# A change to a kernel

A Trainium2 kernel in Tile. Each change is traced through the code before it is run; then its result is given, and at the end why.

## The inputs

From the reference program:

~~~python
D_MODEL = 1024
BATCH = 1
SEQ = 256
DEPTH = 2
HEAD_DIM = 64
NSA_HEADS = 6
NSA_KV_GROUPS = 2
NSA_REP = NSA_HEADS // NSA_KV_GROUPS
N_BRANCH = 3
CMP_LEN = 32
CMP_STRIDE = 16
CMP_HIDDEN = 2 * HEAD_DIM
SEL_BLOCK = 64
SEL_TOP_N = 16
WINDOW = 512
NSA_Q_BLOCK = 32
MLA_HEADS = 5
MLA_Q_RANK = 256
MLA_KV_RANK = 128
MLA_NOPE_DIM = 64
MLA_ROPE_DIM = 32
MLA_V_DIM = 64
ATTN_Q_BLOCK = 128
RET_HEADS = 5
RET_CHUNK = 128
ROPE_THETA = 500000.0
PARTIAL_ROPE_DIM = HEAD_DIM // 4
RET_THETA = 10000.0
D_FF = 4 * D_MODEL
NORM_EPS = 1e-6
NEG_INF = -1e30
FORCE_SCORE = 1e9
NSA_Q_W = NSA_HEADS * HEAD_DIM
NSA_KV_W = NSA_KV_GROUPS * HEAD_DIM
NSA_GATE_W = NSA_HEADS * N_BRANCH
MLA_OUT_W = MLA_HEADS * MLA_V_DIM
RET_W = RET_HEADS * HEAD_DIM
MIX_WIDTH = NSA_Q_W + MLA_OUT_W + RET_W
IN_SIZES = (NSA_Q_W, NSA_KV_W, NSA_KV_W, NSA_KV_W, NSA_KV_W, NSA_KV_W, NSA_KV_W, NSA_GATE_W,
            MLA_Q_RANK, MLA_KV_RANK, MLA_ROPE_DIM, RET_W, RET_W, RET_W, RET_W)
CONV_K = 3
def setup_inputs(seed=0):
    out = dict(first_inputs(seed))
    for name, value in second_inputs(seed + 1).items():
        if name != "x":
            out[name + "_2"] = value
    return out
def setup_inputs(seed=0):
    import zlib
    import numpy as np
    out = dict(_drawn_inputs(seed))
    spreads = {}
    factors = {'cmp_pos_k': 8.0,
     'mla_q_norm': 8.0,
     'mla_kv_norm': 8.0,
     'ret_gn_gain': 6.011,
     'pool_scale_2': 3.314,
     'q_norm_w_2': 8.0,
     'k_norm_w_2': 8.0}
    for name, (base, spread) in spreads.items():
        noise = np.random.default_rng([zlib.crc32(name.encode()), seed]).standard_normal(out[name].shape)
        drawn = base * np.exp(spread * noise) if base else spread * noise
        out[name] = __import__('jax').numpy.asarray(drawn.astype(out[name].dtype))
    for name, factor in factors.items():
        out[name] = (out[name] * factor).astype(out[name].dtype)
    return out
~~~

## The kernel

This version passes the check below. Parts that the changes do not touch are left out, as marked.

~~~python
import math
from contextlib import ExitStack
import numpy as np
import concourse.bass as bass
import concourse.tile as tile
from concourse import mybir
F32 = mybir.dt.float32
F32R = mybir.dt.float32r
BF16 = mybir.dt.bfloat16
I32 = mybir.dt.int32
AF = mybir.ActivationFunctionType
OP = mybir.AluOpType
AX = mybir.AxisListType
D = 1024
S = 256
L = 2
KD = D // 128
FF1 = 4096
FF2 = 2816
EPS = 1e-6
HD = 64
ROPE = {"p": (0, 8), "m": (8, 16), "r": (24, 32), "q": (56, 8)}
NF = 64
def _in_cols():
    off = np.cumsum([0, 384, 128, 128, 128, 128, 128, 128, 18, 256, 128, 32, 320, 320, 320, 320])
    (nsa_q, k_cmp, v_cmp, k_slc, v_slc, k_win, v_win, gate, cq, ckv, kpe, rq, rk, rv, rg) = [
        np.arange(a, b) for a, b in zip(off[:-1], off[1:])]
    q = nsa_q.reshape(2, 3, 64).transpose(1, 0, 2).ravel()
    g = gate.reshape(2, 3, 3).transpose(2, 1, 0).ravel()
    chunks = {
        "nq": q,
        "nk": np.concatenate([k_slc, k_win, k_cmp]),
        "nv": np.concatenate([v_slc, v_win, v_cmp]),
        "mla": np.concatenate([cq, ckv, kpe, g]),
        "rq": rq, "rk": rk, "rv": rv, "rg": rg,
    }
    return chunks
IN1 = _in_cols()
def _in2_cols():
    c = {}
    c["pool"] = np.arange(0, 256)
    u, b, cc = np.arange(256, 512), np.arange(512, 768), np.arange(768, 1024)
    c["cv0"] = np.concatenate([u[:128], cc[:128]])
    c["cv1"] = np.concatenate([u[128:], cc[128:]])
    c["cb"] = b
    for i, n in enumerate("qkv"):
        c["a" + n] = np.arange(1024 + 512 * i, 1024 + 512 * (i + 1))
    g = 2560 + np.arange(3072).reshape(3, 8, 128)
    for m in range(0, 8, 2):
        for b in range(3):
            c[f"g{m}{b}"] = np.concatenate([g[b, m], g[b, m + 1]])
    return c
IN2 = _in2_cols()
def _blk(W, cols=None):
    if cols is not None:
        W = W[:, cols]
    K, N = W.shape
    return W.reshape(K // 128, 128, N)
def _slabs(name, K, n, kstep, nstep):
    out = []
    for c0 in range(0, n, nstep):
        for k0 in range(0, K // 128, kstep):
            out.append((name, k0, min(kstep, K // 128 - k0), c0, min(nstep, n - c0)))
    return out
def plan1():
    p = []
    for n in IN1:
        w = len(IN1[n])
        p += _slabs(n, D, w, 8 if w <= 256 else 4, w)
    p += _slabs("w_out", D, D, 2, D)
    p += _slabs("w_up", D, FF1, 8, 256)
    p += _slabs("w_down", FF1, D, 2, D)
    return p
def plan2():
    p = []
    for n in IN2:
        w = len(IN2[n])
        p += _slabs(n, D, w, 8 if w <= 256 else 4, w)
    p += _slabs("p", D, D, 8, 256)
    p += _slabs("w_out", D, D, 2, D)
    p += _slabs("gu", D, 2 * FF2, 8, 256)
    p += _slabs("w_down", FF2, D, 2, D)
    p += _slabs("ada", D, 6 * D, 4, 512)
    return p
def offsets(plan):
    o, at = {}, 0
    for s in plan:
        o[s] = at
        at += s[2] * 128 * s[4]
    return o, at
def pack(plan, mats):
    o, total = offsets(plan)
    out = np.empty(total, np.float32)
    for s in plan:
        name, k0, kk, c0, n = s
        a = mats[name][k0:k0 + kk, :, c0:c0 + n].transpose(1, 0, 2)
        out[o[s]:o[s] + a.size] = a.ravel()
    return out
def consts():
    c = {}
    c["ident"] = np.eye(128, dtype=np.float32)
    i = np.arange(128)
    c["mask"] = np.where(i[None, :] <= i[:, None], 0.0, -1e30).astype(np.float32)
# ... lines 104 to 116 left out
    bm = np.zeros((128, 2))
# ... lines 118 to 126 left out
    inv.append(np.power(np.float32(500000.0), -e, dtype=np.float32))
    c["inv"] = np.broadcast_to(np.concatenate(inv)[None], (128, 64))
    rc = np.zeros((128, 2, 256))
    for tt in range(2):
# ... lines 131 to 137 left out
def _cat(parts):
    o, at = {}, 0
    for k, v in parts.items():
        o[k] = (at, v.shape[1])
        at += v.shape[1]
    return np.ascontiguousarray(np.concatenate(list(parts.values()), axis=1)), o
def _fm(v):
    return np.ascontiguousarray(v.reshape(-1, 128).T)
def _rows(v):
    return np.broadcast_to(v.reshape(1, -1), (128, v.size))
SMALL1 = {"ln1": 8, "ln2": 8, "pos": 32, "w2": 128, "qn": 2, "kvn": 1}
SMALL2 = {"n1": 8, "n2": 8, "b": 48, "pw": 128, "ps": 2, "cw": 6, "qn": 64, "kn": 64}
def _soff(spec):
    o, at = {}, 0
    for k, n in spec.items():
        o[k] = (at, n)
        at += n
    return o, at
def host(inputs):
    I = {k: np.asarray(v) for k, v in inputs.items()}
    A = {}
# ... lines 159 to 163 left out
    A["c"] = _fm(I["c_2"].reshape(-1))
    out_rows = np.concatenate([np.arange(384).reshape(2, 3, 64).transpose(1, 0, 2).ravel(), np.arange(384, 1024)])
    for l in range(L):
        m = {}
# ... lines 168 to 172 left out
        A[f"w1_{l}"] = pack(plan1(), m)
        A[f"cw1_{l}"] = np.concatenate([I["cmp_w1_" + s][l].reshape(16, 128, 128).transpose(1, 0, 2).reshape(128, -1)
                                        for s in "kv"], axis=1)
        uq = _blk(I["mla_w_uq"][l]).transpose(1, 0, 2).reshape(128, -1)
        ukv = I["mla_w_ukv"][l].reshape(128, 5, 2, 64).transpose(0, 2, 1, 3).reshape(128, -1)
        A[f"mw_{l}"] = np.concatenate([uq, ukv], axis=1)
        sm = {
            "ln1": _fm(I["ln1_gain"][l]), "ln2": _fm(I["ln2_gain"][l]),
            "pos": np.concatenate([I["cmp_pos_" + s][l].reshape(16, 128).T for s in "kv"], axis=1),
            "w2": np.concatenate([I["cmp_w2_" + s][l] for s in "kv"], axis=1),
            "qn": _fm(I["mla_q_norm"][l]), "kvn": _fm(I["mla_kv_norm"][l]),
        }
        A[f"s1_{l}"], _ = _cat(sm)
        A[f"gn_{l}"] = I["ret_gn_gain"][l].reshape(1, 320)
        m = {}
        for n in IN2:
            m[n] = _blk(I["w_in_2"][l], IN2[n])
        m["p"] = _blk(np.concatenate([I["p_pool_2"][l], I["p_conv_2"][l], I["p_attn_2"][l]], axis=0))
        m["w_out"] = _blk(I["w_out_2"][l])
        gu = np.concatenate([I["w_gate_2"][l].reshape(D, -1, 1, 128), I["w_up_2"][l].reshape(D, -1, 1, 128)], axis=2)
        m["gu"] = _blk(gu.reshape(D, -1))
        m["w_down"] = _blk(I["w_down_2"][l])
# ... lines 195 to 197 left out
        cw = I["conv_w_2"][l].reshape(3, 2, 128).transpose(2, 1, 0).reshape(128, -1)
        sm = {
            "n1": _fm(I["norm1_w_2"][l]), "n2": _fm(I["norm2_w_2"][l]), "b": _fm(I["b_ada_2"][l]),
            "pw": pw, "ps": _fm(I["pool_scale_2"][l]), "cw": cw,
            "qn": _rows(I["q_norm_w_2"][l]), "kn": _rows(I["k_norm_w_2"][l]),
        }
        A[f"s2_{l}"], _ = _cat(sm)
        A[f"b2_{l}"] = I["b_ada_2"][l].reshape(1, 6 * D)
    return {k: np.ascontiguousarray(v) for k, v in A.items()}
class Net:
    def __init__(self, tc, ctx, A, out, dump=None):
        self.tc, self.nc, self.A, self.out = tc, tc.nc, A, out
        self.dump = dump or {}
        pool = lambda n, b, **k: ctx.enter_context(tc.tile_pool(name=n, bufs=b, **k))
        self.cp = pool("cp", 1)
        self.raw = pool("raw", 4)
        self.wp = pool("wp", 3)
        self.ap = pool("ap", 2)
        self.wk = pool("wk", 2)
        self.sm = pool("sm", 2)
        self.ps = pool("ps", 1, space=bass.MemoryType.PSUM)
        self.plans = {1: offsets(plan1())[0], 2: offsets(plan2())[0]}
    def c(self, shape, name):
        return self.wk.tile(shape, F32, name=name, tag="c", bufs=7)
    def big_const(self, k):
        a, n = self.o_cst[k]
        t = self.cp.tile([128, n], F32, name=k, tag="bigc")
        self.nc.sync.dma_start(t, self.A["cst"][:, a:a + n])
        return t
    def bank(self, tag):
        return self.ps.tile([128, 512], F32, name="ps_" + tag, tag=tag, bufs={"g": 4, "s": 3, "p": 1}[tag])
    def fetch(self, name, off, row, n):
        a = self.A[name]
        t = self.raw.tile([128, 2048], F32, name="raw")
        self.nc.sync.dma_start(t[:, :n], bass.AP(tensor=a.tensor, offset=a.offset + off, ap=[[row, 128], [1, n]]))
        return t
    def slab(self, b, l, key, split=True):
        name, k0, kk, c0, n = key
        raw = self.fetch(f"w{b}_{l}", self.plans[b][key], kk * n, kk * n)
        if not split:
            return raw[:, :kk * n].rearrange("p (k n) -> p k n", k=kk)
        hi = self.wp.tile([128, 2048], F32R, name="hi")
        lo = self.wp.tile([128, 2048], F32R, name="lo")
        self.split_sb(raw[:, :kk * n], hi[:, :kk * n], lo[:, :kk * n])
        v = lambda t: t[:, :kk * n].rearrange("p (k n) -> p k n", k=kk)
        return v(hi), v(lo)
    def split_sb(self, src, hi, lo):
        self.nc.scalar.activation(hi, src, AF.Copy)
        self.nc.vector.tensor_tensor(lo, src, hi.bitcast(F32), op=OP.subtract)
    def split_ps(self, ps, hi, lo, scale=None):
        if scale is None:
            self.nc.scalar.activation(hi, ps, AF.Copy)
            self.nc.vector.tensor_tensor(lo, ps, hi.bitcast(F32), op=OP.subtract)
        else:
            self.nc.scalar.activation(hi, ps, AF.Copy, scale=scale)
            self.nc.vector.scalar_tensor_tensor(lo, ps, scale, hi.bitcast(F32), op0=OP.mult, op1=OP.subtract)
    def mm3(self, out, l, r, start, stop):
        mm = self.nc.tensor.matmul
        mm(out, l[0], r[0], start=start, stop=False, skip_group_check=True)
        mm(out, l[0], r[1], start=False, stop=False, skip_group_check=True)
        mm(out, l[1], r[0], start=False, stop=stop, skip_group_check=True)
    def mm(self, out, l, r, start=True, stop=True):
        self.nc.tensor.matmul(out, l, r, start=start, stop=stop, skip_group_check=True)
    def pair(self, name, bufs=None):
        return [self.ap.tile([128, KD, S], F32R, name=name + s, tag="act" + s, bufs=bufs) for s in "hl"]
    def rsqrt(self, ms, n, scale, name):
        nc = self.nc
        v = self.sm.tile([128, 16], F32, name="rs_v")[:, :n]
        i = self.sm.tile([128, 16], I32, name="rs_i")[:, :n]
        y = self.sm.tile([128, 16], F32, name=name, bufs=4)[:, :n]
        a = self.sm.tile([128, 16], F32, name="rs_a")[:, :n]
        nc.vector.tensor_scalar(v, ms, scale, EPS, op0=OP.mult, op1=OP.add)
        nc.vector.tensor_scalar(i, v.bitcast(I32), 1, None, op0=OP.logical_shift_right)
        nc.vector.tensor_scalar(y.bitcast(I32), i, -1.0, 1597463007.0, op0=OP.mult, op1=OP.add)
        nc.vector.tensor_scalar(v, v, -0.5, None, op0=OP.mult)
        for _ in range(3):
            if n == 1:
                nc.vector.scalar_tensor_tensor(a, y, v, y, op0=OP.mult, op1=OP.mult)
            else:
                nc.vector.tensor_tensor(a, y, y, op=OP.mult)
                nc.vector.tensor_tensor(a, a, v, op=OP.mult)
            nc.vector.scalar_tensor_tensor(y, a, 1.5, y, op0=OP.add, op1=OP.mult)
        return y
    def rope(self, x, kind, t, nh, eng=None):
        e = eng or self.nc.vector
        off, nf = ROPE[kind]
        T = self.T
# ... lines 285 to 288 left out
        bv = b.rearrange("p (h two f) -> p h two f", h=nh, two=2)
        cc = T[:, t, None, 0:2, off:off + nf].to_broadcast([128, nh, 2, nf])
        ns = T[:, t, None, 2, off:off + nf].to_broadcast([128, nh, nf])
        s = T[:, t, None, 3, off:off + nf].to_broadcast([128, nh, nf])
        e.tensor_tensor(av, xv, cc, op=OP.mult)
        e.tensor_tensor(bv[:, :, 0], xv[:, :, 1], ns, op=OP.mult)
        e.tensor_tensor(bv[:, :, 1], xv[:, :, 0], s, op=OP.mult)
        e.tensor_tensor(xv, av, bv, op=OP.add)
    def setup(self):
        nc, A, cp = self.nc, self.A, self.cp
        self.x = cp.tile([128, 2, D], F32, name="x")
# ... lines 300 to 305 left out
        keep = cp.tile([128, split], F32, name="cst")
        at = o["decay"][0]
# ... lines 308 to 312 left out
        def C(k):
            a, n = o[k]
            return keep[:, a:a + n] if a < split else once[:, a - split:a - split + n]
        self.ident = C("ident")
        self.cneg = C("cneg").rearrange("p (t n) -> p t n", t=2)
        self.cok = C("cok").rearrange("p (t n) -> p t n", t=2)
        self.bm = C("bm")
        inv = C("inv")
        self.identb = cp.tile([128, 128], BF16, name="identb")
        self.maskb = cp.tile([128, 128], BF16, name="maskb")
        nc.vector.tensor_copy(self.identb, self.ident)
        nc.vector.tensor_copy(self.maskb, C("mask"))
        self.ones = cp.tile([128, 128], F32, name="ones")
        nc.vector.memset(self.ones, 1.0)
        posi = cp.tile([128, 2, 2], I32, name="posi")
# ... lines 328 to 330 left out
        pos = cp.tile([128, 2, 2], F32, name="posf")
        nc.vector.tensor_copy(pos, posi)
        wk = self.wk
        ang = wk.tile([128, 2, NF], F32, name="su0", tag="c", bufs=7)
        r = wk.tile([128, 2, NF], F32, name="su1", tag="c", bufs=7)
        k = wk.tile([128, 2, NF], F32, name="su2", tag="c", bufs=7)
# ... lines 337 to 349 left out
        pi = 3.1415925
        nc.vector.tensor_scalar(r, r, -pi, pi, op0=OP.max, op1=OP.min)
        self.T = cp.tile([128, 2, 4, NF], F32, name="T")
# ... lines 353 to 361 left out
        for l in range(L):
            for lst, nm, oo, nn in ((self.s1, "s1", o1, n1), (self.s2, "s2", o2, n2)):
                t = cp.tile([128, nn], F32, name=f"{nm}_{l}")
                nc.sync.dma_start(t, A[f"{nm}_{l}"])
                lst.append({k: t[:, a:a + n] for k, (a, n) in oo.items()})
        cv = cp.tile([128, 8], F32, name="cv")
        ct = cp.tile([128, 8], F32, name="ct")
        self.csil = cp.tile([128, 8], F32, name="csil")
        nc.sync.dma_start(cv, A["c"])
        nc.scalar.activation(ct, cv, AF.Tanh, scale=0.5)
        nc.vector.scalar_tensor_tensor(ct, ct, 1.0, cv, op0=OP.add, op1=OP.mult)
        nc.vector.tensor_scalar(self.csil, ct, 0.5, None, op0=OP.mult)
        self.kcb = cp.tile([128, 2, 16], F32, name="kcb")
        nc.vector.memset(self.kcb, 0.0)
        self.hid = cp.tile([128, 4, 2, 16], F32, name="hid")
        nc.vector.memset(self.hid, 0.0)
    def sumsq(self, t):
        ss = self.sm.tile([128, 2], F32, name="ss")
        junk = self.c([128, 512], "junk")
        for c in range(2):
            self.nc.scalar.activation(junk, self.x[:, t, c * 512:(c + 1) * 512], AF.Square, accum_out=ss[:, c:c + 1])
        s = self.sm.tile([128, 1], F32, name="ss1")
        self.nc.vector.tensor_tensor(s, ss[:, 0:1], ss[:, 1:2], op=OP.add)
        return s
    def rstd(self, t, name):
        return self.rsqrt(self.sumsq(t), 1, 1.0 / D, name)
    def raw_T(self, h, gain, t):
        nc = self.nc
        for c in range(2):
            p = self.bank("s").rearrange("p (k n) -> p k n", k=4)
            for k in range(4):
                nc.tensor.transpose(p[:, k], self.x[:, t, (c * 4 + k) * 128:(c * 4 + k + 1) * 128], self.ident)
            for k in range(4):
                kk = c * 4 + k
                sl = slice(t * 128, (t + 1) * 128)
                self.split_ps(p[:, k], h[0][:, kk, sl], h[1][:, kk, sl], scale=gain[:, kk:kk + 1])
    def mod_T(self, h, a, sh, rs, t):
        nc = self.nc
        xs = self.wk.tile([128, D], F32, name="xs", tag="qkT", bufs=1)
# ... lines 401 to 413 left out
    def gemm_tok(self, b, l, name, h, post):
        keys = [k for k in self.plans[b] if k[0] == name]
        n = keys[0][4]
        W = [(k, self.slab(b, l, k)) for k in keys]
        for t in range(2):
            p = self.bank("g")
            sl = slice(t * 128, (t + 1) * 128)
            for key, w in W:
                for k in range(key[2]):
                    kk = key[1] + k
                    self.mm3(p[:, :n], (h[0][:, kk, sl], h[1][:, kk, sl]), (w[0][:, k], w[1][:, k]),
                             kk == 0, kk == KD - 1)
            post(t, p)
    def gemm_feat(self, w, h, cols, out, start=True, stop=True):
        for k in range(KD):
            self.mm3(out, (w[0][:, k, cols], w[1][:, k, cols]), (h[0][:, k], h[1][:, k]), start and k == 0,
                     stop and k == KD - 1)
    def acc_tok(self):
        return [[self.bank("g") for _ in range(2)] for _ in range(2)]
    def down(self, acc, parts, first, last):
        for t in range(2):
            sl = slice(t * 128, (t + 1) * 128)
            for c in range(2):
                for i, (h, w) in enumerate(parts):
                    for k in range(2):
                        self.mm3(acc[t][c], (h[0][:, k, sl], h[1][:, k, sl]),
                                 (w[0][:, k, c * 512:(c + 1) * 512], w[1][:, k, c * 512:(c + 1) * 512]),
                                 first and i == 0 and k == 0, last and i == len(parts) - 1 and k == 1)
    def attn(self, units, O, gate=None, first=True, last=True, scale=None):
        nc = self.nc
        nu = len(units)
        nm = self.sm.tile([128, 2, 3], F32, name="nm")
        su = self.sm.tile([128, 2, 2], F32, name="su")
        P = self.wk.tile([128, 2, 384], F32, name="P", bufs=2)
        sc = []
        for u, (q, k, v, row) in enumerate(units):
            p = self.bank("s")
            self.mm(p[:, 0:128], q[:, 0:128], k[:, 0:128], True, False)
            self.mm(p[:, 0:128], self.identb, self.maskb, False, True)
            self.mm(p[:, 128:384], q[:, 128:256], k, True, False)
            self.mm(p[:, 256:384], self.identb, self.maskb, False, True)
            nc.vector.tensor_reduce(nm[:, u], p[:, 0:384].rearrange("p (b n) -> p b n", b=3), axis=AX.X, op=OP.max,
                                    negate=True)
            sc.append(p)
        nc.vector.tensor_tensor(nm[:, :nu, 1], nm[:, :nu, 1], nm[:, :nu, 2], op=OP.min)
        for u, p in enumerate(sc):
            nc.scalar.activation(P[:, u, 0:128], p[:, 0:128], AF.Exp, bias=nm[:, u, 0:1], accum_out=su[:, 0, u:u + 1])
            nc.scalar.activation(P[:, u, 128:384], p[:, 128:384], AF.Exp, bias=nm[:, u, 1:2],
                                 accum_out=su[:, 1, u:u + 1])
        r = self.sm.tile([128, 2, 2], F32, name="rr")
        nc.vector.tensor_scalar(r[:, :, :nu], su[:, :, :nu], 1e-30, None, op0=OP.max)
        nc.vector.reciprocal(r[:, :, :nu], r[:, :, :nu])
        if gate is not None:
            nc.vector.tensor_tensor(r[:, :, :nu], r[:, :, :nu], gate, op=OP.mult)
        for u, (q, k, v, row) in enumerate(units):
            nc.vector.tensor_scalar(P[:, u, 0:128], P[:, u, 0:128], r[:, 0, u:u + 1], None, op0=OP.mult)
            nc.vector.tensor_scalar(P[:, u, 128:384], P[:, u, 128:384], r[:, 1, u:u + 1], None, op0=OP.mult)
            pt = self.bank("p")
            for j in range(3):
                nc.tensor.transpose(pt[:, j * 128:(j + 1) * 128], P[:, u, j * 128:(j + 1) * 128], self.ident)
            PT = self.wk.tile([128, 384], F32, name="PT", bufs=2)
            nc.scalar.activation(PT, pt[:, :384], AF.Copy)
            self.mm(O[row:row + 64, 0:256], v[0], PT[:, 0:256], first, False)
            self.mm(O[row:row + 64, 128:256], v[1], PT[:, 256:384], False, last)
    def mod_begin(self, l):
        cp = self.cp
        m = {
            "fm": cp.tile([128, 32], F32, name=f"modfm{l}"),
            "g1": cp.tile([128, D], F32, name="g1b", tag="g1b"),
            "g2": cp.tile([128, D], F32, name="g2b", tag="g2b"),
        }
        return m
    def mod_chunk(self, l, m, ch):
# ... lines 487 to 489 left out
        for half in range(2):
            w = self.slab(2, l, ("ada", half * 4, 4, ch * 512, 512), split=False)
            for k in range(4):
                kk = half * 4 + k
                cs = self.csil[:, kk:kk + 1]
                if kk == 0:
                    nc.vector.tensor_scalar(acc, w[:, k], cs, None, op0=OP.mult)
                else:
                    nc.vector.scalar_tensor_tensor(acc, w[:, k], cs, acc, op0=OP.mult, op1=OP.add)
        p = self.bank("p")
        if piece in (2, 5):
            dst = m["g1" if piece == 2 else "g2"][:, c0:c0 + 512]
            a = self.A[f"b2_{l}"]
            nc.sync.dma_start(dst, bass.AP(tensor=a.tensor, offset=a.offset + ch * 512, ap=[[0, 128], [1, 512]]))
            self.mm(p, self.ones, acc)
            nc.vector.tensor_tensor(dst, p, dst, op=OP.add)
        else:
            for j in range(4):
                self.mm(p[:, j:j + 1], acc[:, j * 128:(j + 1) * 128], self.ones[:, 0:1])
            i = {0: 0, 1: 1, 3: 2, 4: 3}[piece] * 8 + c0 // 128
            nc.vector.tensor_tensor(m["fm"][:, i:i + 4], p[:, 0:4], self.s2[l]["b"][:, ch * 4:ch * 4 + 4], op=OP.add)
    def mod_end(self, l, m):
        nc = self.nc
        s = self.s2[l]
        a = self.cp.tile([128, 2, 8], F32, name=f"moda{l}")
        fm = m["fm"].rearrange("p (i k) -> p i k", i=4)
        for i, n in ((0, "n1"), (1, "n2")):
            nc.vector.scalar_tensor_tensor(a[:, i], fm[:, 2 * i + 1], 1.0, s[n], op0=OP.add, op1=OP.mult)
        m["a1"], m["a2"], m["sh1"], m["sh2"] = a[:, 0], a[:, 1], fm[:, 0], fm[:, 2]
    def layer1(self, l, fill):
        nc, wk, s = self.nc, self.wk, self.s1[l]
        x = self.x
        h = self.pair("h")
        rs = []
        for t in range(2):
            self.raw_T(h, s["ln1"], t)
            rs.append(self.rstd(t, "rst"))
        mix = self.pair("mix")
        ts = lambda t: slice(t * 128, (t + 1) * 128)
        qkT = wk.tile([128, 5, S], F32, name="qkT", bufs=1)
        qT, kT = qkT[:, 0:3], qkT[:, 3:5]
        nv = wk.tile([128, 2, 256], F32, name="nv", bufs=1)
        X = [self.c([128, 2, 128], f"X{kv}") for kv in range(2)]
        G = wk.tile([128, 2, 18], F32, name="G", bufs=1)
        def post_nq(t, p):
            a = self.c([128, 384], "nq")
            nc.scalar.activation(a, p[:, :384], AF.Copy, scale=rs[t])
            self.rope(a.rearrange("p (h d) -> p h d", d=HD)[:, :, 0:16], "p", t, 6)
            pt = self.bank("p").rearrange("p (k n) -> p k n", k=4)
            for j in range(3):
                nc.tensor.transpose(pt[:, j], a[:, j * 128:(j + 1) * 128], self.ident)
            nc.scalar.activation(qT[:, :, ts(t)], pt[:, 0:3], AF.Copy, scale=0.125)
        def pairs_T(a, kv, t):
            pt = self.bank("p").rearrange("p (k n) -> p k n", k=4)
            two = self.c([128, 2, 2, 64], "two")
            av = a.rearrange("p (g d) -> p g d", g=2)
            for z in range(2):
                nc.gpsimd.tensor_copy(two[:, :, z], av)
            for g in range(2):
                nc.tensor.transpose(pt[:, g], two[:, g].rearrange("p z d -> p (z d)"), self.ident)
            for lp in range(2):
                pr = slice(lp * 64, lp * 64 + 64)
                src = pt[pr, 0:2].rearrange("p g (m two) -> p g m two", two=2)[:, :, :, lp]
                (nc.vector.tensor_copy if lp else nc.scalar.copy)(X[kv][pr, :, t * 64:(t + 1) * 64], src)
        def post_nk(t, p):
            a = self.c([128, 384], "nk")
            nc.scalar.activation(a, p[:, :384], AF.Copy, scale=rs[t])
            self.rope(a.rearrange("p (h d) -> p h d", d=HD)[:, :, 0:16], "p", t, 6)
            pt = self.bank("p").rearrange("p (k n) -> p k n", k=4)
            for j in range(2):
                nc.tensor.transpose(pt[:, j], a[:, j * 128:(j + 1) * 128], self.ident)
            nc.vector.tensor_copy(kT[:, :, ts(t)], pt[:, 0:2])
            pairs_T(a[:, 256:384], 0, t)
        def post_nv(t, p):
            nc.scalar.activation(nv[:, t], p[:, :256], AF.Copy, scale=rs[t])
            a = self.c([128, 128], "vcmp")
            nc.scalar.activation(a, p[:, 256:384], AF.Copy, scale=rs[t])
            pairs_T(a, 1, t)
        self.gemm_tok(1, l, "nq", h, post_nq)
        self.gemm_tok(1, l, "nk", h, post_nk)
        self.gemm_tok(1, l, "nv", h, post_nv)
        mqT = wk.tile([96, 5, S], F32, name="mqT", bufs=1)
        mkT = wk.tile([96, 5, S], F32, name="mkT", bufs=1)
        mv = wk.tile([128, 2, 320], F32, name="mv", bufs=1)
        mw = self.fetch(f"mw_{l}", 0, 1600, 1600)
        uq = mw[:, :960].rearrange("p (k n) -> p k n", k=2)
        ukv = mw[:, 960:1600]
        def post_mla(t, p):
            a = self.c([128, 434], "mla")
            nc.scalar.activation(a, p[:, :434], AF.Copy, scale=rs[t])
            nc.scalar.activation(G[:, t], a[:, 416:434], AF.Tanh, scale=0.5)
            nc.vector.tensor_scalar(G[:, t], G[:, t], 0.5, 0.5, op0=OP.mult, op1=OP.add)
            ms = self.sm.tile([128, 2], F32, name="mss")
            junk = self.c([128, 512], "junk")
            nc.scalar.activation(junk[:, :256], a[:, 0:256], AF.Square, accum_out=ms[:, 0:1])
            nc.scalar.activation(junk[:, 256:384], a[:, 256:384], AF.Square, accum_out=ms[:, 1:2])
            nc.vector.tensor_scalar(ms[:, 0:1], ms[:, 0:1], 0.5, None, op0=OP.mult)
            r = self.rsqrt(ms, 2, 1.0 / 128, "mrs")
            rq = self.sm.tile([128, 1], F32, name="mrq")
            nc.vector.tensor_scalar(rq, r[:, 0:1], 96.0 ** -0.5, None, op0=OP.mult)
            self.rope(a[:, None, 384:416], "m", t, 1)
            pt = self.bank("p").rearrange("p (k n) -> p k n", k=4)
            cT = self.c([128, 3, 128], "cT")
            for j in range(3):
                nc.tensor.transpose(pt[:, j], a[:, j * 128:(j + 1) * 128], self.ident)
                gain = s["qn"][:, j:j + 1] if j < 2 else s["kvn"]
                nc.scalar.activation(cT[:, j], pt[:, j], AF.Copy, scale=gain)
            q = self.c([128, 5, 96], "mq")
            pq = self.bank("s")
            for j in range(2):
                self.mm(pq[:, :480], cT[:, j], uq[:, j], j == 0, j == 1)
            nc.scalar.activation(q, pq[:, :480].rearrange("p (h d) -> p h d", h=5), AF.Copy, scale=rq)
            self.rope(q[:, :, 64:96], "m", t, 5)
            k = self.c([128, 5, 96], "mk")
            pk = self.bank("s")
            self.mm(pk[:, :320], cT[:, 2], ukv[:, 0:320])
            nc.scalar.activation(k[:, :, 0:64], pk[:, :320].rearrange("p (h d) -> p h d", h=5), AF.Copy,
                                 scale=r[:, 1:2])
            nc.gpsimd.tensor_copy(k[:, :, 64:96], a[:, None, 384:416].to_broadcast([128, 5, 32]))
            pv = self.bank("s")
            self.mm(pv[:, :320], cT[:, 2], ukv[:, 320:640])
            nc.vector.tensor_scalar(mv[:, t], pv[:, :320], r[:, 1:2], None, op0=OP.mult)
            for src, dst in ((q, mqT), (k, mkT)):
                for h0 in (0, 3):
                    n = min(3, 5 - h0)
                    pt = self.bank("p").rearrange("p (k n) -> p k n", k=4)
                    for j in range(n):
                        nc.tensor.transpose(pt[:96, j], src[:, h0 + j], self.ident)
                    nc.vector.tensor_copy(dst[:, h0:h0 + n, ts(t)], pt[:96, 0:n])
        self.gemm_tok(1, l, "mla", h, post_mla)
        hp = self.bank("s")
        for kv in range(2):
            cw = self.fetch(f"cw1_{l}", kv * 2048, 4096, 2048).rearrange("p (j n) -> p j n", j=16)
            XX = self.c([128, 2, 2, 128], "XX")
            for z in range(2):
                at = (kv * 2 + z) * 8
                pos = s["pos"][:, None, at:at + 8].to_broadcast([128, 32, 8])
                nc.vector.tensor_tensor(XX[:, z].rearrange("p g (n j) -> p (g n) j", j=8),
                                        X[kv].rearrange("p g (n j) -> p (g n) j", j=8), pos, op=OP.add)
            for j in range(16):
                z, jj = divmod(j, 8)
                rhs = XX[:, z].rearrange("p g (n j) -> p g n j", j=8)[:, :, z:z + 15, jj]
                self.mm(hp[:, kv * 32:kv * 32 + 30], cw[:, j], rhs, j == 0, j == 15)
        g0 = self.c([128, 2, 2, 15], "ge0")
        g1 = self.c([128, 2, 2, 15], "ge1")
        hv = hp[:, 0:64].rearrange("p (kv n) -> p kv n", kv=2)[:, :, 0:30].rearrange("p kv (g n) -> p kv g n", g=2)
        for kv in range(2):
            nc.scalar.copy(g0[:, kv], hv[:, kv])
        nc.vector.tensor_tensor(g1, g0, g0, op=OP.mult)
        nc.vector.tensor_scalar(g1, g1, 0.044715, 1.0, op0=OP.mult, op1=OP.add)
        nc.vector.tensor_tensor(g1, g1, g0, op=OP.mult)
        nc.scalar.activation(g1, g1, AF.Tanh, scale=math.sqrt(2 / math.pi))
        nc.vector.tensor_scalar(g1, g1, 0.5, 0.5, op0=OP.mult, op1=OP.add)
        for kv in range(2):
            nc.vector.tensor_tensor(self.hid[:, kv, :, 0:15], g1[:, kv], g0[:, kv], op=OP.mult)
        nc.vector.tensor_copy(self.hid[:, 2:4], self.hid[:, None, 1].to_broadcast([128, 2, 2, 16]))
        kp = self.bank("p")
        for g in range(2):
# ... lines 648 to 650 left out
        vcb = self.c([96, 2, 64], "vcb")
        for g in range(2):
            nc.vector.tensor_scalar(vcb[:, g], kp[0:96, 64:128], self.bm[0:96, g:g + 1], None, op0=OP.mult)
        sp = self.bank("s")
        for t in range(2):
            for r in range(3):
                at = (t * 3 + r) * 32
                self.mm(sp[:, at:at + 32], qT[:, r, ts(t)], self.kcb.rearrange("p g n -> p (g n)"))
        sc = self.c([128, 2, 6, 16], "sc")
        mx = self.sm.tile([128, 2, 6], F32, name="cmx")
        for t in range(2):
            nc.vector.tensor_tensor(sc[:, t], sp[:, t * 96:(t + 1) * 96].rearrange("p (h n) -> p h n", h=6),
                                    self.cneg[:, t, None].to_broadcast([128, 6, 16]), op=OP.add)
        nc.vector.tensor_reduce(mx, sc, axis=AX.X, op=OP.max)
        scf, mxf = sc.rearrange("p t h n -> p (t h) n"), mx.rearrange("p t h -> p (t h)")
        bc = lambda a: a[:, :, None].to_broadcast([128, 12, 16])
        nc.vector.tensor_tensor(scf, scf, bc(mxf), op=OP.subtract)
        nc.scalar.activation(sc, sc, AF.Exp)
        for t in range(2):
            nc.vector.tensor_tensor(sc[:, t], sc[:, t], self.cok[:, t, None].to_broadcast([128, 6, 16]), op=OP.mult)
        nc.vector.tensor_reduce(mx, sc, axis=AX.X, op=OP.add)
        nc.vector.tensor_scalar(mx, mx, 1e-30, None, op0=OP.max)
        nc.vector.reciprocal(mx, mx)
        nc.vector.tensor_tensor(mx, mx, G[:, :, 0:6], op=OP.mult)
        nc.vector.tensor_tensor(scf, scf, bc(mxf), op=OP.mult)
        pt = self.bank("p")
        for t in range(2):
            nc.tensor.transpose(pt[0:96, ts(t)], sc[:, t].rearrange("p h n -> p (h n)"), self.ident)
        pcT = self.c([96, S], "pcT")
        nc.scalar.copy(pcT, pt[0:96, 0:S])
        vcf = vcb.rearrange("p g d -> p (g d)")
        for r in range(3):
            O = self.bank("s")
            self.mm(O[:, 0:S], vcf[r * 32:(r + 1) * 32, :], pcT[r * 32:(r + 1) * 32], True, False)
            for br in range(2):
                units = []
                for g in range(2):
                    v = [nv[:, t, br * 128 + g * 64:br * 128 + g * 64 + 64] for t in range(2)]
                    units.append((qT[g * 64:(g + 1) * 64, r], kT[g * 64:(g + 1) * 64, br], v, g * 64))
                at = (br + 1) * 6 + r * 2
                self.attn(units, O, gate=G[:, :, at:at + 2], first=False, last=br == 1)
            self.split_ps(O[:, 0:S], mix[0][:, r], mix[1][:, r])
        for h0 in (0, 2, 4):
            O = self.bank("s")
            n = min(2, 5 - h0)
            units = []
            for u in range(n):
                hh = h0 + u
                v = [mv[:, t, hh * 64:(hh + 1) * 64] for t in range(2)]
                units.append((mqT[:, hh], mkT[:, hh], v, u * 64))
            self.attn(units, O)
            pr = slice(0, n * 64)
            self.split_ps(O[pr, 0:S], mix[0][pr, 3 + h0 // 2], mix[1][pr, 3 + h0 // 2])
        rt = wk.tile([128, 2, 3, S], F32, name="rt", bufs=1)
        rT = {"rq": rt[:, 0], "rk": rt[:, 1]}
        rv = wk.tile([128, 2, 320], F32, name="rv", bufs=1)
        gg = wk.tile([128, 2, 320], F32, name="gg", bufs=1)
        gn = self.c([128, 320], "gn")
        a = self.A[f"gn_{l}"]
        nc.sync.dma_start(gn, bass.AP(tensor=a.tensor, offset=a.offset, ap=[[0, 128], [1, 320]]))
        def post_r(n):
            def post(t, p):
                a = self.c([128, 320], n)
                nc.scalar.activation(a, p[:, :320], AF.Copy, scale=rs[t])
                self.rope(a.rearrange("p (h d) -> p h d", d=HD), "r", t, 5)
                pt = self.bank("p").rearrange("p (k n) -> p k n", k=4)
                for j in range(3):
                    w = min(128, 320 - j * 128)
                    nc.tensor.transpose(pt[:w, j], a[:, j * 128:j * 128 + w], self.ident)
                nc.vector.tensor_copy(rT[n][:, 0:2, ts(t)], pt[:, 0:2])
                nc.scalar.copy(rT[n][0:64, 2, ts(t)], pt[0:64, 2])
            return post
        def post_rv(t, p):
            nc.scalar.activation(rv[:, t], p[:, :320], AF.Copy, scale=rs[t])
        def post_rg(t, p):
            th, gs = self.c([128, 320], "th"), self.c([128, 320], "gs")
            nc.scalar.activation(gs, p[:, :320], AF.Copy, scale=rs[t])
            nc.scalar.activation(th, gs, AF.Tanh, scale=0.5)
            nc.vector.scalar_tensor_tensor(th, th, 1.0, gs, op0=OP.add, op1=OP.mult)
            nc.vector.scalar_tensor_tensor(gg[:, t], th, 0.5, gn, op0=OP.mult, op1=OP.mult)
        self.gemm_tok(1, l, "rq", h, post_r("rq"))
        self.gemm_tok(1, l, "rk", h, post_r("rk"))
        self.gemm_tok(1, l, "rv", h, post_rv)
        self.gemm_tok(1, l, "rg", h, post_rg)
        ro = [self.bank("s") for _ in range(2)]
        for hh in range(5):
            row, j = (hh % 2) * 64, hh // 2
            q, k = rT["rq"][row:row + 64, j], rT["rk"][row:row + 64, j]
            sp = self.bank("p")
            self.mm(sp[:, 0:256], k[:, 0:128], q)
            self.mm(sp[:, 256:384], k[:, 128:256], q[:, 128:256])
            sd = wk.tile([128, 384], F32, name="sd", tag="PT", bufs=2)
# ... lines 743 to 748 left out
        for t in range(2):
            st = self.sm.tile([128, 5, 6], F32, name="st")
            mvr = self.sm.tile([128, 5, 2], F32, name="mvr")
            for hh in range(5):
                nc.vector.bn_stats(st[:, hh], ro[t][:, hh * 64:(hh + 1) * 64])
                nc.vector.bn_aggr(mvr[:, hh], st[:, hh])
            r5 = self.rsqrt(mvr[:, :, 1], 5, 1.0, "r5")
            y = self.c([128, 384], "ry")
            nc.gpsimd.memset(y[:, 0:64], 0.0)
            for hh in range(5):
                o = slice(hh * 64, (hh + 1) * 64)
# ... lines 760 to 763 left out
            for j in range(3):
                nc.tensor.transpose(pt[:, j], y[:, j * 128:(j + 1) * 128], self.ident)
            self.split_ps(pt[64:128, 0], mix[0][64:128, 5, ts(t)], mix[1][64:128, 5, ts(t)])
            self.split_ps(pt[:, 1:3], mix[0][:, 6:8, ts(t)], mix[1][:, 6:8, ts(t)])
        acc = self.acc_tok()
        W = [self.slab(1, l, ("w_out", k0, 2, 0, D)) for k0 in (0, 2)]
# ... lines 770 to 776 left out
        for t in range(2):
# ... lines 778 to 782 left out
            q = self.sm.tile([128, 1], F32, name="rsq")
# ... lines 784 to 788 left out
        for u in range(nu):
# ... lines 790 to 794 left out
            hid = [self.ap.tile([128, 2, S], F32R, name="hid" + z, bufs=2) for z in "hl"]
# ... lines 796 to 810 left out
    def between(self):
        nc = self.nc
        fg = self.wk.tile([128, D], F32, name="xs", tag="qkT", bufs=1)
        a = self.A["fg"]
        nc.sync.dma_start(fg, bass.AP(tensor=a.tensor, offset=a.offset, ap=[[0, 128], [1, D]]))
        for t in range(2):
            r = self.rstd(t, "rst")
            nc.vector.scalar_tensor_tensor(self.x[:, t], self.x[:, t], r, fg, op0=OP.mult, op1=OP.mult)
    def layer2(self, l, m, fill):
        nc, wk, s, x = self.nc, self.wk, self.s2[l], self.x
        ts = lambda t: slice(t * 128, (t + 1) * 128)
# ... lines 822 to 825 left out
        T = {n: wk.tile([128, 4, S], F32, name=n + "a", tag="m" + n + "T", bufs=1) for n in "qk"}
        av = wk.tile([128, 2, 512], F32, name="av", tag="rt", bufs=1)
        def post_qk(n):
            def post(t, p):
# ... lines 830 to 832 left out
                ss = self.sm.tile([128, 8], F32, name="qss")
# ... lines 834 to 847 left out
        for j in range(4):
            O = self.bank("s")
# ... lines 850 to 856 left out
        def feat2(name):
            w = self.slab(2, l, (name, 0, 8, 0, 256))
            p = self.bank("g")
            for i in range(2):
                self.gemm_feat(w, h, slice(i * 128, (i + 1) * 128), p[:, i * S:(i + 1) * S])
            return p.rearrange("p (i n) -> p i n", i=2)
        p = feat2("pool")
        cs = lambda n: self.c([128, 2, 272], n)
        U, B = cs("U"), cs("B")
        PP = self.c([128, 2, S], "PP")
# ... lines 867 to 890 left out
            self.split_ps(p[:, i], y[0][:, i], y[1][:, i], scale=s["ps"][:, i:i + 1])
        cvs = []
        cw = s["cw"].rearrange("p (i k) -> p i k", i=2)
# ... lines 894 to 909 left out
        for mm in range(0, 8, 2):
# ... lines 911 to 928 left out
            mg = [self.ap.tile([128, 2, S], F32R, name="hid" + z, bufs=2) for z in "hl"]
# ... lines 930 to 944 left out
        for u in range(nu):
            hid = [self.ap.tile([128, 2, S], F32R, name="hid" + z, bufs=2) for z in "hl"]
# ... lines 947 to 963 left out
    def residual(self, acc, g):
        nc = self.nc
        for t in range(2):
            for c in range(2):
                cs = slice(c * 512, (c + 1) * 512)
                tmp = self.c([128, 512], "rtmp")
                nc.vector.tensor_tensor(tmp, acc[t][c], g[:, cs], op=OP.mult)
                nc.vector.tensor_tensor(self.x[:, t, cs], tmp, self.x[:, t, cs], op=OP.add)
# ... lines 972 to 991 left out
def build(tc, A, out, dump=None):
    with ExitStack() as ctx:
        Net(tc, ctx, A, out, dump).run()
def kernel(**inputs):
    import concourse.bacc as bacc
    from concourse.bass_utils import run_bass_kernel_spmd
    arrays = host(inputs)
    nc = bacc.Bacc("TRN2", target_bir_lowering=False, num_devices=1)
    A = {k: nc.dram_tensor(f"in_{k}", v.shape, mybir.dt.from_np(v.dtype), kind="ExternalInput").ap()
         for k, v in arrays.items()}
    out = nc.dram_tensor("out_0_dram", (S, D), F32, kind="ExternalOutput").ap()
    with tile.TileContext(nc) as tc:
        build(tc, A, out)
    r = run_bass_kernel_spmd(nc, [{f"in_{k}": v for k, v in arrays.items()}], core_ids=[0])
    return r.results[0]["out_0_dram"].reshape(1, S, D)
~~~

## The check

Each version is built for the chip and then run in the instruction-level simulator with its race detector on. The run must end, and the outputs must be finite and agree with the reference within bounds. A version can fail by a data race, a semaphore race, a deadlock, NaN or inf, wrong values, a read of memory that it has not written, or a refusal by the build. The simulator fills memory that was never written with NaN and refuses most reads of bytes that still belong to an earlier tile. Tile gives a tile its slot at its first write; tiles of one tag take their slots in the order in which the code first writes them, while other ready work may be reordered; a deadlock over slots is found when the kernel is built. The race detector takes semaphore waits and drains, with what follows from them, as order. Queue order serves between TensorE's matmuls and transposes, except in the row-tile case below; on another engine it does not order a compute instruction's write after an earlier compute instruction's read, whatever the distance. It also counts as data races, when nothing orders them, two engines on one PSUM bank and 32-partition quadrant, reads included; two matmuls from different row tiles of one tiling mode into one bank and quadrant; and two Pool instructions in which different Q7 cores both read or both write the same 16 partitions, the cores being counted from each operand's start partition. A wait on an engine's compute instruction covers its earlier compute instructions. Most reads of SBUF or PSUM bytes last written under another tensor's name are refused, padding included.

## Change 1, to the kernel above

~~~diff
--- before.py
+++ after.py
@@ -225,7 +225,7 @@
         self.nc.sync.dma_start(t, self.A["cst"][:, a:a + n])
         return t
     def bank(self, tag):
-        return self.ps.tile([128, 512], F32, name="ps_" + tag, tag=tag, bufs={"g": 4, "s": 3, "p": 1}[tag])
+        return self.ps.tile([128, 512], F32, name="ps_" + tag, tag="b", bufs=8)
     def fetch(self, name, off, row, n):
         a = self.A[name]
         t = self.raw.tile([128, 2048], F32, name="raw")
@@ -568,6 +568,79 @@
         self.gemm_tok(1, l, "nq", h, post_nq)
         self.gemm_tok(1, l, "nk", h, post_nk)
         self.gemm_tok(1, l, "nv", h, post_nv)
+        hp = self.bank("s")
+        for kv in range(2):
+            cw = self.fetch(f"cw1_{l}", kv * 2048, 4096, 2048).rearrange("p (j n) -> p j n", j=16)
+            XX = self.c([128, 2, 2, 128], "XX")
+            for z in range(2):
+                at = (kv * 2 + z) * 8
+                pos = s["pos"][:, None, at:at + 8].to_broadcast([128, 32, 8])
+                nc.vector.tensor_tensor(XX[:, z].rearrange("p g (n j) -> p (g n) j", j=8),
+                                        X[kv].rearrange("p g (n j) -> p (g n) j", j=8), pos, op=OP.add)
+            for j in range(16):
+                z, jj = divmod(j, 8)
+                rhs = XX[:, z].rearrange("p g (n j) -> p g n j", j=8)[:, :, z:z + 15, jj]
+                self.mm(hp[:, kv * 32:kv * 32 + 30], cw[:, j], rhs, j == 0, j == 15)
+        g0 = self.c([128, 2, 2, 15], "ge0")
+        g1 = self.c([128, 2, 2, 15], "ge1")
+        hv = hp[:, 0:64].rearrange("p (kv n) -> p kv n", kv=2)[:, :, 0:30].rearrange("p kv (g n) -> p kv g n", g=2)
+        for kv in range(2):
+            nc.scalar.copy(g0[:, kv], hv[:, kv])
+        nc.vector.tensor_tensor(g1, g0, g0, op=OP.mult)
+        nc.vector.tensor_scalar(g1, g1, 0.044715, 1.0, op0=OP.mult, op1=OP.add)
+        nc.vector.tensor_tensor(g1, g1, g0, op=OP.mult)
+        nc.scalar.activation(g1, g1, AF.Tanh, scale=math.sqrt(2 / math.pi))
+        nc.vector.tensor_scalar(g1, g1, 0.5, 0.5, op0=OP.mult, op1=OP.add)
+        for kv in range(2):
+            nc.vector.tensor_tensor(self.hid[:, kv, :, 0:15], g1[:, kv], g0[:, kv], op=OP.mult)
+        nc.vector.tensor_copy(self.hid[:, 2:4], self.hid[:, None, 1].to_broadcast([128, 2, 2, 16]))
+        kp = self.bank("p")
+        for g in range(2):
+            self.mm(kp[g * 64:(g + 1) * 64, 0:16], s["w2"][:, 0:64], self.hid[:, 0, g])
+            nc.scalar.copy(self.kcb[g * 64:(g + 1) * 64, g], kp[g * 64:(g + 1) * 64, 0:16])
+        self.mm(kp[0:96, 64:128], self.hid[:, 1:4].rearrange("p r g n -> p (r g n)"), s["w2"][:, 64:128])
+        vcb = self.c([96, 2, 64], "vcb")
+        for g in range(2):
+            nc.vector.tensor_scalar(vcb[:, g], kp[0:96, 64:128], self.bm[0:96, g:g + 1], None, op0=OP.mult)
+        sp = self.bank("s")
+        for t in range(2):
+            for r in range(3):
+                at = (t * 3 + r) * 32
+                self.mm(sp[:, at:at + 32], qT[:, r, ts(t)], self.kcb.rearrange("p g n -> p (g n)"))
+        sc = self.c([128, 2, 6, 16], "sc")
+        mx = self.sm.tile([128, 2, 6], F32, name="cmx")
+        for t in range(2):
+            nc.vector.tensor_tensor(sc[:, t], sp[:, t * 96:(t + 1) * 96].rearrange("p (h n) -> p h n", h=6),
+                                    self.cneg[:, t, None].to_broadcast([128, 6, 16]), op=OP.add)
+        nc.vector.tensor_reduce(mx, sc, axis=AX.X, op=OP.max)
+        scf, mxf = sc.rearrange("p t h n -> p (t h) n"), mx.rearrange("p t h -> p (t h)")
+        bc = lambda a: a[:, :, None].to_broadcast([128, 12, 16])
+        nc.vector.tensor_tensor(scf, scf, bc(mxf), op=OP.subtract)
+        nc.scalar.activation(sc, sc, AF.Exp)
+        for t in range(2):
+            nc.vector.tensor_tensor(sc[:, t], sc[:, t], self.cok[:, t, None].to_broadcast([128, 6, 16]), op=OP.mult)
+        nc.vector.tensor_reduce(mx, sc, axis=AX.X, op=OP.add)
+        nc.vector.tensor_scalar(mx, mx, 1e-30, None, op0=OP.max)
+        nc.vector.reciprocal(mx, mx)
+        nc.vector.tensor_tensor(mx, mx, G[:, :, 0:6], op=OP.mult)
+        nc.vector.tensor_tensor(scf, scf, bc(mxf), op=OP.mult)
+        pt = self.bank("p")
+        for t in range(2):
+            nc.tensor.transpose(pt[0:96, ts(t)], sc[:, t].rearrange("p h n -> p (h n)"), self.ident)
+        pcT = self.c([96, S], "pcT")
+        nc.scalar.copy(pcT, pt[0:96, 0:S])
+        vcf = vcb.rearrange("p g d -> p (g d)")
+        for r in range(3):
+            O = self.bank("s")
+            self.mm(O[:, 0:S], vcf[r * 32:(r + 1) * 32, :], pcT[r * 32:(r + 1) * 32], True, False)
+            for br in range(2):
+                units = []
+                for g in range(2):
+                    v = [nv[:, t, br * 128 + g * 64:br * 128 + g * 64 + 64] for t in range(2)]
+                    units.append((qT[g * 64:(g + 1) * 64, r], kT[g * 64:(g + 1) * 64, br], v, g * 64))
+                at = (br + 1) * 6 + r * 2
+                self.attn(units, O, gate=G[:, :, at:at + 2], first=False, last=br == 1)
+            self.split_ps(O[:, 0:S], mix[0][:, r], mix[1][:, r])
         mqT = wk.tile([96, 5, S], F32, name="mqT", bufs=1)
         mkT = wk.tile([96, 5, S], F32, name="mkT", bufs=1)
         mv = wk.tile([128, 2, 320], F32, name="mv", bufs=1)
@@ -617,79 +690,6 @@
                         nc.tensor.transpose(pt[:96, j], src[:, h0 + j], self.ident)
                     nc.vector.tensor_copy(dst[:, h0:h0 + n, ts(t)], pt[:96, 0:n])
         self.gemm_tok(1, l, "mla", h, post_mla)
-        hp = self.bank("s")
-        for kv in range(2):
-            cw = self.fetch(f"cw1_{l}", kv * 2048, 4096, 2048).rearrange("p (j n) -> p j n", j=16)
-            XX = self.c([128, 2, 2, 128], "XX")
-            for z in range(2):
-                at = (kv * 2 + z) * 8
-                pos = s["pos"][:, None, at:at + 8].to_broadcast([128, 32, 8])
-                nc.vector.tensor_tensor(XX[:, z].rearrange("p g (n j) -> p (g n) j", j=8),
-                                        X[kv].rearrange("p g (n j) -> p (g n) j", j=8), pos, op=OP.add)
-            for j in range(16):
-                z, jj = divmod(j, 8)
-                rhs = XX[:, z].rearrange("p g (n j) -> p g n j", j=8)[:, :, z:z + 15, jj]
-                self.mm(hp[:, kv * 32:kv * 32 + 30], cw[:, j], rhs, j == 0, j == 15)
-        g0 = self.c([128, 2, 2, 15], "ge0")
-        g1 = self.c([128, 2, 2, 15], "ge1")
-        hv = hp[:, 0:64].rearrange("p (kv n) -> p kv n", kv=2)[:, :, 0:30].rearrange("p kv (g n) -> p kv g n", g=2)
-        for kv in range(2):
-            nc.scalar.copy(g0[:, kv], hv[:, kv])
-        nc.vector.tensor_tensor(g1, g0, g0, op=OP.mult)
-        nc.vector.tensor_scalar(g1, g1, 0.044715, 1.0, op0=OP.mult, op1=OP.add)
-        nc.vector.tensor_tensor(g1, g1, g0, op=OP.mult)
-        nc.scalar.activation(g1, g1, AF.Tanh, scale=math.sqrt(2 / math.pi))
-        nc.vector.tensor_scalar(g1, g1, 0.5, 0.5, op0=OP.mult, op1=OP.add)
-        for kv in range(2):
-            nc.vector.tensor_tensor(self.hid[:, kv, :, 0:15], g1[:, kv], g0[:, kv], op=OP.mult)
-        nc.vector.tensor_copy(self.hid[:, 2:4], self.hid[:, None, 1].to_broadcast([128, 2, 2, 16]))
-        kp = self.bank("p")
-        for g in range(2):
-            self.mm(kp[g * 64:(g + 1) * 64, 0:16], s["w2"][:, 0:64], self.hid[:, 0, g])
-            nc.scalar.copy(self.kcb[g * 64:(g + 1) * 64, g], kp[g * 64:(g + 1) * 64, 0:16])
-        self.mm(kp[0:96, 64:128], self.hid[:, 1:4].rearrange("p r g n -> p (r g n)"), s["w2"][:, 64:128])
-        vcb = self.c([96, 2, 64], "vcb")
-        for g in range(2):
-            nc.vector.tensor_scalar(vcb[:, g], kp[0:96, 64:128], self.bm[0:96, g:g + 1], None, op0=OP.mult)
-        sp = self.bank("s")
-        for t in range(2):
-            for r in range(3):
-                at = (t * 3 + r) * 32
-                self.mm(sp[:, at:at + 32], qT[:, r, ts(t)], self.kcb.rearrange("p g n -> p (g n)"))
-        sc = self.c([128, 2, 6, 16], "sc")
-        mx = self.sm.tile([128, 2, 6], F32, name="cmx")
-        for t in range(2):
-            nc.vector.tensor_tensor(sc[:, t], sp[:, t * 96:(t + 1) * 96].rearrange("p (h n) -> p h n", h=6),
-                                    self.cneg[:, t, None].to_broadcast([128, 6, 16]), op=OP.add)
-        nc.vector.tensor_reduce(mx, sc, axis=AX.X, op=OP.max)
-        scf, mxf = sc.rearrange("p t h n -> p (t h) n"), mx.rearrange("p t h -> p (t h)")
-        bc = lambda a: a[:, :, None].to_broadcast([128, 12, 16])
-        nc.vector.tensor_tensor(scf, scf, bc(mxf), op=OP.subtract)
-        nc.scalar.activation(sc, sc, AF.Exp)
-        for t in range(2):
-            nc.vector.tensor_tensor(sc[:, t], sc[:, t], self.cok[:, t, None].to_broadcast([128, 6, 16]), op=OP.mult)
-        nc.vector.tensor_reduce(mx, sc, axis=AX.X, op=OP.add)
-        nc.vector.tensor_scalar(mx, mx, 1e-30, None, op0=OP.max)
-        nc.vector.reciprocal(mx, mx)
-        nc.vector.tensor_tensor(mx, mx, G[:, :, 0:6], op=OP.mult)
-        nc.vector.tensor_tensor(scf, scf, bc(mxf), op=OP.mult)
-        pt = self.bank("p")
-        for t in range(2):
-            nc.tensor.transpose(pt[0:96, ts(t)], sc[:, t].rearrange("p h n -> p (h n)"), self.ident)
-        pcT = self.c([96, S], "pcT")
-        nc.scalar.copy(pcT, pt[0:96, 0:S])
-        vcf = vcb.rearrange("p g d -> p (g d)")
-        for r in range(3):
-            O = self.bank("s")
-            self.mm(O[:, 0:S], vcf[r * 32:(r + 1) * 32, :], pcT[r * 32:(r + 1) * 32], True, False)
-            for br in range(2):
-                units = []
-                for g in range(2):
-                    v = [nv[:, t, br * 128 + g * 64:br * 128 + g * 64 + 64] for t in range(2)]
-                    units.append((qT[g * 64:(g + 1) * 64, r], kT[g * 64:(g + 1) * 64, br], v, g * 64))
-                at = (br + 1) * 6 + r * 2
-                self.attn(units, O, gate=G[:, :, at:at + 2], first=False, last=br == 1)
-            self.split_ps(O[:, 0:S], mix[0][:, r], mix[1][:, r])
         for h0 in (0, 2, 4):
             O = self.bank("s")
             n = min(2, 5 - h0)
~~~

### Trace

1. The hunks in order.
 - `bank`: the three PSUM tags g (4), s (3), p (1) become one tag `"b"` with `bufs=8`; the shape [128, 512] F32 and the names stay.
 - First big hunk of `layer1`: the compressed branch (`hp`, `XX`, `kp`, `vcb`, `sp`, `sc`, `mx`, `pcT`, then the `for r in range(3)` attention into `mix`) is inserted after `self.gemm_tok(1, l, "nv", h, post_nv)` and before `mqT`, `mw` and `post_mla`. It touches tag c, raw, the sm tags, `kcb`, `hid`, `X`, `nv`, `qT`, `kT`, `G`, `mix`.
 - Second hunk: the same lines are removed after `self.gemm_tok(1, l, "mla", h, post_mla)`.

2. Space in PSUM: [128, 512] F32 is 2048 bytes per partition, one bank. The old total was 4+3+1 = 8 banks and the new one is 8 of one tag. The Trainium skill's PSUM page gives 8 banks of 2 KiB per partition, so it fits exactly.

3. Can the shared tag deadlock on slots? In `gemm_tok` one accumulator lives while `post` takes others; `post_mla` at t=0 has p, pt, pq, pk, pv and more pt's in turn, each freed by a copy that needs no later bank. In `attn` the live set is O, two score banks and `pt`: four. `acc_tok` holds four, leaving four for the FFN's temporaries, whose lines are partly left out. The two `ro` banks add `sp` and `pt`. No printed place needs a ninth bank to free an eighth. Closed for the printed lines.

4. Tag c with 7 slots in the moved block. First writes after `X[0]` and `X[1]` run XX, XX, ge0, ge1, vcb: with the two X that is 7. The next, `sc`, needs the oldest, `X[0]`, whose last reader is the kv=0 `XX` add, already earlier in the code. `pcT` takes the slot of `X[1]`, likewise read out. The temporaries of `post_nk` and `post_nv` end with their transposes and copies. Closes.

5. Raw slots: `cw` for kv=0 and 1 now come before `mw`. The two `cw` tiles are read by the 32 matmuls into `hp`, which wait only on `XX`. `mw` is fetched afterwards and read in `post_mla`. There are four slots and no cycle.

6. Inputs of the moved block, writer by writer. `X[kv]` is written in `pairs_T`, called from `post_nk` (kv=0) and `post_nv` (kv=1), for t=0 and 1: before. `qT` comes from `post_nq`, `kT` from `post_nk`, `nv` from `post_nv`: before. `kcb`, `hid` and their zeros come from `setup`: before. `s["pos"]`, `s["w2"]`, `cneg`, `cok`, `bm`: constants loaded in `setup`. `mix` is written here before `split_ps` reads its high half back.

7. Besides `ident`, `identb` and `maskb`, which also come from `setup`, that leaves `G`. Its tile is `G = wk.tile([128, 2, 18], F32, name="G", bufs=1)`, made inside `layer1`, so each layer has a new one. Who writes it? Only `post_mla`: `nc.scalar.activation(G[:, t], a[:, 416:434], AF.Tanh, scale=0.5)` and then the in-place `tensor_scalar` on `G[:, t]`. `post_mla` runs from `self.gemm_tok(1, l, "mla", h, post_mla)`, which now stands after the moved block. Neither `post_nq`, `post_nk`, `post_nv` nor `pairs_T` names `G`.

8. Following the read at l=0: `nc.vector.tensor_tensor(mx, mx, G[:, :, 0:6], op=OP.mult)` reads 12 values per partition with no earlier write. Could Tile order the later write ahead of it? Tile tracks dependencies in code order, so a write traced after the read is held behind it as a write after a read; reordering cannot bring it forward. The second place is `gate=G[:, :, at:at + 2]` with `at = (br + 1) * 6 + r * 2`: columns 6 to 17 over r = 0..2, read six times inside `attn` in the `r * gate` multiply, equally unwritten. The gates' source `a[:, 416:434]` is the mla projection, not computed at that point.

9. What would the read see? Tile gives a slot at the first write, so `G` has none at the read, or its bytes are unfilled memory holding NaN, or another tile's. Any NaN would spread through `mx` into `sc`, `pcT`, `O` and `mix`, but the offending act is the read itself. At l=1 the same happens with a fresh `G`.

10. Remaining: `kp` sees PE writes and ScalarE or VectorE reads within one tile, and `kcb` is read before its next-layer rewrite; Tile orders both. The vcf/pcT matmuls at rows 0, 32, 64 go to separate `O` tiles, one per r. Nothing else is met earlier.

11. Weighing: the unwritten read of `G` is certain on every schedule and in both layers, and comes before any value could be compared. The bank merge looks sound. The forecast is a refusal of a read of unwritten memory, with NaN as the less likely form in which it shows.

Verdict before the run: it reads memory that it has not written, or goes out of bounds (chance of passing: 2 in 100).

### Result

The version read memory that it had not written, or went out of bounds.

~~~text
RuntimeError: Attempt to read data for sbuf tensor G_238 (id: 53) accessed memory that's uninitialized
~~~

## Trying a fix

Steps 7 and 8 found this: `G_238` is the gate tile, read unwritten by `G[:, :, 0:6]` and `gate=G[:, :, at:at + 2]`. Both reads must follow `post_mla` at t=0 and 1; only the gated tail moves back, leaving the ungated compressed work hoisted.

~~~diff
--- before.py
+++ after.py
@@ -623,23 +623,4 @@
         nc.vector.tensor_scalar(mx, mx, 1e-30, None, op0=OP.max)
         nc.vector.reciprocal(mx, mx)
-        nc.vector.tensor_tensor(mx, mx, G[:, :, 0:6], op=OP.mult)
-        nc.vector.tensor_tensor(scf, scf, bc(mxf), op=OP.mult)
-        pt = self.bank("p")
-        for t in range(2):
-            nc.tensor.transpose(pt[0:96, ts(t)], sc[:, t].rearrange("p h n -> p (h n)"), self.ident)
-        pcT = self.c([96, S], "pcT")
-        nc.scalar.copy(pcT, pt[0:96, 0:S])
-        vcf = vcb.rearrange("p g d -> p (g d)")
-        for r in range(3):
-            O = self.bank("s")
-            self.mm(O[:, 0:S], vcf[r * 32:(r + 1) * 32, :], pcT[r * 32:(r + 1) * 32], True, False)
-            for br in range(2):
-                units = []
-                for g in range(2):
-                    v = [nv[:, t, br * 128 + g * 64:br * 128 + g * 64 + 64] for t in range(2)]
-                    units.append((qT[g * 64:(g + 1) * 64, r], kT[g * 64:(g + 1) * 64, br], v, g * 64))
-                at = (br + 1) * 6 + r * 2
-                self.attn(units, O, gate=G[:, :, at:at + 2], first=False, last=br == 1)
-            self.split_ps(O[:, 0:S], mix[0][:, r], mix[1][:, r])
         mqT = wk.tile([96, 5, S], F32, name="mqT", bufs=1)
         mkT = wk.tile([96, 5, S], F32, name="mkT", bufs=1)
@@ -691,4 +672,23 @@
                     nc.vector.tensor_copy(dst[:, h0:h0 + n, ts(t)], pt[:96, 0:n])
         self.gemm_tok(1, l, "mla", h, post_mla)
+        nc.vector.tensor_tensor(mx, mx, G[:, :, 0:6], op=OP.mult)
+        nc.vector.tensor_tensor(scf, scf, bc(mxf), op=OP.mult)
+        pt = self.bank("p")
+        for t in range(2):
+            nc.tensor.transpose(pt[0:96, ts(t)], sc[:, t].rearrange("p h n -> p (h n)"), self.ident)
+        pcT = self.c([96, S], "pcT")
+        nc.scalar.copy(pcT, pt[0:96, 0:S])
+        vcf = vcb.rearrange("p g d -> p (g d)")
+        for r in range(3):
+            O = self.bank("s")
+            self.mm(O[:, 0:S], vcf[r * 32:(r + 1) * 32, :], pcT[r * 32:(r + 1) * 32], True, False)
+            for br in range(2):
+                units = []
+                for g in range(2):
+                    v = [nv[:, t, br * 128 + g * 64:br * 128 + g * 64 + 64] for t in range(2)]
+                    units.append((qT[g * 64:(g + 1) * 64, r], kT[g * 64:(g + 1) * 64, br], v, g * 64))
+                at = (br + 1) * 6 + r * 2
+                self.attn(units, O, gate=G[:, :, at:at + 2], first=False, last=br == 1)
+            self.split_ps(O[:, 0:S], mix[0][:, r], mix[1][:, r])
         for h0 in (0, 2, 4):
             O = self.bank("s")
~~~

Both halves of `G` are now written before either read. The new risk is tag c: `sc` and `vcb` live across `post_mla`, whose `a`, `junk`, `cT`, `q` and `k` bring the count to at most 7 of 7. The passing version held `X[0]` and `X[1]` there instead, so the count is unchanged. No PSUM bank crosses the mla block, and the merged tag keeps the old total of 8. A fault in left-out lines remains possible but unlikely. Chance of passing: 90 in 100.

The patched version passed the check.

The run confirms that the moved tail reads written gates and that one tag with 8 banks builds and computes right values; it was not run on a chip. The patch cures the fault. It gives up hoisting the gated tail, attention over `br` included. "at most 7 of 7" is unsupported: `junk` is done before `cT` and `k` exist, while the temporaries of `rope`, partly left out, are not counted.

## Why change 1 failed

The deciding rule is the check's own: most reads of memory that the version has not written are refused, this `tensor_tensor` read of `G` among them. A write traced later is kept behind an earlier read, so no schedule helps. Before the change, both `post_mla` calls stood ahead of these reads in code order and protected them.

On a chip (not run) the gates would be leftover SBUF bytes, so the first attention branch gets wrong weights: harm, by the code.

The trace in hindsight. Step 7 decided it, by listing the writers of `G`; step 8 correctly excluded reordering, and its counts hold.

Step 4 is false in "First writes after `X[0]` and `X[1]` run XX, XX": `X[1]` is first written in `post_nv` at t=0, so the `vcmp` and `two` tiles of t=1 come between, and `X[0]` comes earlier still. Its slot argument also passed over `rope`, whose lines are partly left out. Its claim that `sc` "needs the oldest, `X[0]`" is unsupported as well: slots come from a free pool, so any released c slot serves. The starting kernel passed with more than seven c tiles written between the first write of `X[0]` and its last read, which strict rotation would not allow.

Step 5 says too much in "which wait only on `XX`": the 32 matmuls also wait for the `cw` loads and for the bank of `hp`. Neither wait depends on `mw`, so its finding of no cycle stands.

Step 9 left the form open; the message settles it as uninitialized bytes, not another tile's. The failing version already got past the build, and the patched version passed with the merged bank tag, so the merge that steps 2 and 3 judged sound holds in the simulator.

To carry over. When a block is moved ahead of other code, list every tile it reads and find each writer, including those inside `post` callbacks, and check that the call running that callback still comes first.
